# A change to a kernel

A Trainium2 kernel in Tile for eight cores. Each change is traced through the code before it is run; then its result is given, and at the end why.

## The inputs

From the reference program:

~~~python
D_MODEL = 1024
BATCH = 1
SEQ = 256
DEPTH = 2
MIX_A = 512
SGU_GROUPS = 4
SGU_DG = MIX_A // SGU_GROUPS
CHUNK = 128
N_Q_HEADS = 8
N_KV_HEADS = 2
HEAD_DIM = 64
GQ = N_Q_HEADS // N_KV_HEADS
MIX_B = N_Q_HEADS * HEAD_DIM
MIX_WIDTH = MIX_A + MIX_B
WINDOW = 128
BLOCK = 128
N_BUCKETS = 32
MAX_DISTANCE = 128
D_FF = 2816
IN_COLS = 2 * MIX_A + MIX_B + 2 * N_KV_HEADS * HEAD_DIM
EPS = 1e-6
NEG_INF = -1e30
kernel_name = "hybrid_sgu_swa_macaron_encoder"
_drawn_inputs = setup_float32
def setup_float32(seed: int = 0) -> dict:
    key = jax.random.key(0)
    ks = jax.random.split(key, 20)
    f = jnp.float32
    nrm = lambda k, shape, scale: jax.random.normal(k, shape, f) * scale
    gain = lambda k, shape: 1.0 + 0.05 * jax.random.normal(k, shape, f)
    return {
        "x": jax.random.normal(ks[0], (BATCH, SEQ, D_MODEL), f),
        "ffn1_norm": gain(ks[1], (DEPTH, D_MODEL)),
        "ffn1_w_in": nrm(ks[2], (DEPTH, D_MODEL, 2 * D_FF), D_MODEL ** -0.5),
        "ffn1_w_out": nrm(ks[3], (DEPTH, D_FF, D_MODEL), D_FF ** -0.5),
        "mix_norm": gain(ks[4], (DEPTH, D_MODEL)),
        "w_mix_in": nrm(ks[5], (DEPTH, D_MODEL, IN_COLS), D_MODEL ** -0.5),
        "sgu_norm": gain(ks[6], (DEPTH, MIX_A)),
        "sgu_w": nrm(ks[7], (DEPTH, SGU_GROUPS, CHUNK, CHUNK), 0.5 * CHUNK ** -0.5),
        "sgu_b": gain(ks[8], (DEPTH, SGU_GROUPS, CHUNK)),
        "q_norm": gain(ks[9], (DEPTH, HEAD_DIM)),
        "k_norm": gain(ks[10], (DEPTH, HEAD_DIM)),
        "sink": nrm(ks[11], (DEPTH, N_Q_HEADS), 0.5),
        "rel_bias": nrm(ks[12], (N_BUCKETS, N_Q_HEADS), 0.5),
        "w_mix_out": nrm(ks[13], (DEPTH, MIX_WIDTH, D_MODEL), MIX_WIDTH ** -0.5),
        "ffn2_norm": gain(ks[14], (DEPTH, D_MODEL)),
        "ffn2_w_in": nrm(ks[15], (DEPTH, D_MODEL, 2 * D_FF), D_MODEL ** -0.5),
        "ffn2_w_out": nrm(ks[16], (DEPTH, D_FF, D_MODEL), D_FF ** -0.5),
    }
def setup_float32(seed=0):
    import zlib
    import numpy as np
    out = dict(_drawn_inputs(seed))
    spreads = {}
    factors = {'sgu_norm': 3.929, 'q_norm': 8.0, 'k_norm': 8.0, 'sink': 8.0}
    for name, (base, spread) in spreads.items():
        noise = np.random.default_rng([zlib.crc32(name.encode()), seed]).standard_normal(out[name].shape)
        drawn = base * np.exp(spread * noise) if base else spread * noise
        out[name] = __import__('jax').numpy.asarray(drawn.astype(out[name].dtype))
    for name, factor in factors.items():
        out[name] = (out[name] * factor).astype(out[name].dtype)
    return out
def setup_inputs():
    return {k: jnp.asarray(v).astype(jnp.bfloat16) for k, v in setup_float32(0).items()}
~~~

## The kernel

This version passes the check below. Parts that the changes do not touch are left out, as marked.

~~~python
import math
import ml_dtypes
import numpy as np
from concourse import mybir
import concourse.bass as bass
BF = mybir.dt.bfloat16
HF = mybir.dt.float16
F32 = mybir.dt.float32
A = mybir.AluOpType
AF = mybir.ActivationFunctionType
AX = mybir.AxisListType
ET = mybir.EngineType
G8 = [list(range(8))]
ALL = ("core_a", "core_b", "hbm")
D = 1024
# ... lines 16 to 48 left out
def kernel(tc, ins, outs):
    nc = tc.nc
    PE, V, S, P = nc.tensor, nc.vector, nc.scalar, nc.gpsimd
# ... lines 52 to 60 left out
    ):
# ... lines 62 to 69 left out
        rs = [[rp.tile([8, 128], BF, name=f"rs{s}{h}") for h in range(2)] for s in range(5)]
        shared = [t[:] for grp in (*ra.values(), *rcs.values(), *rca.values(), rh01, rh2, *rg, *rs) for t in grp]
        cst = wp.tile([33, 512], BF, name="cst")
        ident = wp.tile([128, 128], BF, name="ident")
        identh = wp.tile([128, 128], HF, name="identh")
        idhalf = wp.tile([128, 128], HF, name="idhalf")
        identf = wp.tile([128, 128], F32, name="identf")
        ones = wp.tile([128, 128], BF, name="ones")
        blk = wp.tile([128, 128], BF, name="blk")
        ehi = wp.tile([8, 128], BF, name="ehi")
        elo = wp.tile([8, 128], BF, name="elo")
        eps1 = wp.tile([128, 1], F32, name="eps1")
        eps2 = wp.tile([128, 1], F32, name="eps2")
        xa = [wp.tile([128, 1024], BF, name=f"xa{h}") for h in range(2)]
        xo = [wp.tile([128, 128], BF, name=f"xo{h}") for h in range(2)]
        grow = wp.tile([13, 128], BF, name="grow")
        gcol = wp.tile([128, 13], F32, name="gcol")
        wg, wu, wo = {}, {}, {}
        for f, l in FF:
            wg[f, l] = wp.tile([128, 8, 352], BF, name=f"wg{f}{l}")
            wu[f, l] = wp.tile([128, 8, 352], BF, name=f"wu{f}{l}")
            wo[f, l] = wp.tile([128, 3, 1024] if (f, l) != (2, 1) else [128, 3, 8, 128], BF, name=f"wo{f}{l}")
        wm = [wp.tile([128, 8, 384], BF, name=f"wm{l}") for l in range(2)]
        wmo = [wp.tile([64, 2, 8, 128], BF, name=f"wmo{l}") for l in range(2)]
        wsn = wp.tile([128, 2, 128], BF, name="wsn")
        wsT = [wp.tile([128, 128], BF, name=f"wsT{l}") for l in range(2)]
        brow = wp.tile([1, 2, 128], BF, name="brow")
        gqr = wp.tile([2, 64], BF, name="gqr")
        gkr = wp.tile([2, 64], BF, name="gkr")
        gqk2 = wp.tile([2, 2, 64], F32, name="gqk2")
        gqkc = wp.tile([128, 2], F32, name="gqkc")
        gs = wp.tile([128, 2, 64], BF, name="gs")
        snk = wp.tile([128, 2], BF, name="snk")
# ... lines 103 to 110 stand in the diff
        def release(us, inst=None):
            debt[0] += us
            while wq and debt[0] > 0:
                c, fn = wq.pop(0)
                debt[0] -= c
                i = fn()
                if inst is not None:
                    dep(i, inst)
        def ld_in(f, l):
            w = ins[f"ffn{f}_w_in"][l, :, :]
# ... lines 121 to 123 left out
        def ld_out(f, l):
            w = ins[f"ffn{f}_w_out"][l, :, :]
            t = wo[f, l]
            for k in range(3):
                n = (128, 128, 96)[k]
                if (f, l) == (2, 1):
                    s = w[:, bass.ds(pid * 128, 128)].rearrange("(r q) d -> r q d", q=352)[:, 128 * k : 128 * k + n, :].rearrange("r p d -> p r d")
                    wq.append((1.4, lambda s=s, n=n, k=k: nc.sync.dma_start(out=t[0:n, k, :, :], in_=s)))
                else:
                    s = w[128 * k : 128 * k + n, :] if f == 1 else w[bass.ds(pid * 352 + 128 * k, n), :]
                    wq.append((0.75, lambda s=s, n=n, k=k: nc.sync.dma_start(out=t[0:n, k, :], in_=s)))
        def ld_mix(l):
            w = ins["w_mix_in"][l, :, :]
# ... lines 137 to 140 left out
            v = ins["w_mix_out"][l, :, :]
            for i in range(2):
                wq.append((0.73, lambda i=i: nc.sync.dma_start(out=wmo[l][:, i, :, :], in_=v[512 * i : 512 * i + 512, :].rearrange("(r p) d -> p r d", p=64))))
        with tc.manual_schedule(engines={ET.PE, ET.DVE, ET.Activation, ET.Pool, ET.SP}):
            ld_in(1, 0)
            ld_out(1, 0)
            ld_mix(0)
            for f, l in ((2, 0), (1, 1)):
                ld_in(f, l)
                ld_out(f, l)
# ... lines 151 to 158 stand in the diff
            S.dma_start(out=grow[9:11, :], in_=ins["mix_norm"][:, :])
            S.dma_start(out=grow[11:13, :], in_=ins["ffn2_norm"][:, :])
            release(4.2)
            for h in range(2):
                nc.sync.dma_start(out=xo[h][:], in_=x[0, 128 * h : 128 * h + 128, bass.ds(pid * 128, 128)])
            nc.sync.dma_start(out=grow[8:9, :], in_=ins["ffn1_norm"][1:2, bass.ds(pid * 128, 128)])
            release(2.2)
            P.memset(identf[:], 0.0)
# ... lines 167 to 176 stand in the diff
            V.memset(relc[32:33, :], -1.0e30)
            V.tensor_copy(ident[:], identf[:])
            V.memset(blk[:], 0.0)
            V.memset(blk[0:64, 0:64], 1.0 / 64)
            V.memset(blk[64:128, 64:128], 1.0 / 64)
            V.memset(ehi[:], EHI)
# ... lines 183 to 185 left out
            V.tensor_copy(identh[:], identf[:])
            V.tensor_scalar(out=idhalf[:], in0=identf[:], scalar1=0.5, scalar2=None, op0=A.mult)
            with tc.collective(replica_groups=G8, shared_outs=shared, sems=len(shared)) as cc:
# ... lines 189 to 193 left out
                    cc.wait_inc(s, inc, acquire=[dst])
                def a2a(dst, src):
                    xchg(dst[:], src[:], rearrange="R p S f -> S p R f")
                def ag(dst, src, pat="R p f -> S p R f"):
                    xchg(dst[:], src[:], repeat=pat)
                xin, rows, ss0 = [None, None], [None, None], [None, None]
# ... lines 200 to 219 stand in the diff
                        if pend[h]:
                            pend[h].pop(0)()
                def bc_mm(h, o):
                    if rows[h] is None:
                        PE.matmul(o, ss0[h][:].to_broadcast([128, 128]), identf[:], start=True, stop=True)
                    else:
                        PE.matmul(o, ones[0:8, :], rows[h][:], start=True, stop=True)
                def rstd1(src, name, scale, eps):
                    t = sb.tile([128, src.shape[-1]], F32, name="ln" + name, tag="ln" + name)
                    S.activation(t[:], src, AF.Ln, scale=scale, bias=eps[:])
                    return t
                def rstd2(o, t):
# ... lines 232 to 259 stand in the diff
                    uu = sb.tile([128, 3, 128], HF, name="uu", tag="uu")
                    hh = sb2.tile([128, 3, 128], HF, name="hh", tag="hh")
                    parts = [(128, slice(0, 2)), (96, slice(2, 3))]
                    def bc(n, k):
                        return ibc[0:n, :].unsqueeze(1).to_broadcast([n, k.stop - k.start, 128])
                    for n, k in parts:
                        V.tensor_tensor(out=gg[0:n, k, :], in0=(pg if k.start == 0 else pg2[:].unsqueeze(1))[:, :, :], in1=bc(n, k), op=A.mult)
                    for n, k in parts:
                        S.activation(ee[0:n, k, :], gg[0:n, k, :], AF.Exp, scale=-1.0)
                    for n, k in parts:
                        S.activation(ee[0:n, k, :], ee[0:n, k, :], AF.Ln, bias=1.0)
# ... lines 271 to 276 stand in the diff
                    return hh
# ... lines 278 to 285 stand in the diff
                            o = (o0, o1)[d // 4]
                            PE.matmul(o[:, d % 4, :], w[0:n, k, 128 * d : 128 * d + 128], hh[0:n, k, :], start=(k == 0 and d % 4 == 0), stop=(k == 2 and d % 4 == 3))
                        if k == 1:
                            mid()
                    po = sb.tile([128, 8, 128], HF, name="po", tag=f"po{h}")
                    V.tensor_copy(po[:, 0:4, :], o0[:])
                    ev = S.activation(po[:, 4:8, :], o1[:], AF.Copy)
                    a2a(ra[st][h], po)
                    release(3.2, ev)
                def finish_half(h, st, red, gi):
                    xs = sb.tile([128, 128], HF, name="xs", tag=f"xs{h}")
                    V.scalar_tensor_tensor(out=xs[:], in0=red[:], scalar=gcol[:, gi : gi + 1], in1=xg[h][:], op0=A.mult, op1=A.add)
                    ag(rg[st][h], xs)
                    xn = sb2.tile([128, 128], F32, name="xn", tag=f"xold{h}")
                    V.tensor_tensor(out=xn[:], in0=red[:], in1=xold[h][:], op=A.add)
                    sq = sb.tile([128, 128], BF, name="sq", tag=f"sq{h}")
                    S.activation(sq[:], xn[:], AF.Square)
                    xold[h] = xn
# ... lines 304 to 310 stand in the diff
                    ag(rs[st][h], row, "R p f -> S (R p) f")
                    if h == 1 and st in (0, 1, 3, 4):
                        release(4.5, ev)
                    if gi != 12:
                        ng = NEXT[gi]
# ... lines 316 to 322 stand in the diff
                    xin[h], rows[h] = rg[st][h], rs[st][h]
# ... lines 324 to 330 stand in the diff
                    return [part1, lambda: stats(h, st, box[0], gi)]
                hhs = [None, None]
# ... lines 333 to 343 stand in the diff
                    w = wo[f, l]
                    for h in range(2):
                        flush(h)
                        hh = ffn_in(h, f, l)
# ... lines 348 to 354 stand in the diff
                                PE.matmul(red[:], lt, w[0 : (128, 128, 96)[k], k, r, :], start=(k == 0 and r == 0), stop=(k == 2 and r == 7))
                        xs = sb.tile([128, 128], BF, name="xsf", tag=f"xsf{h}")
                        V.scalar_tensor_tensor(out=xs[:], in0=red[:], scalar=0.5, in1=xg[h][:], op0=A.mult, op1=A.add)
                        ag(rg[st][h], xs)
                        nc.sync.dma_start(out=out[0, 128 * h : 128 * h + 128, :], in_=rg[st][h][:].rearrange("p a b -> p (a b)"))
                def do_mix(l, st, gi):
                    pqk, pz, pzu, sm, sqk, qkT, vbt, iv, ibc, pexp, den, psc, red = ([None] * 2 for _ in range(13))
                    tt, sg, yy, rv = ([None] * 2 for _ in range(4))
                    V_ = (128, slice(0, 128))
# ... lines 364 to 373 stand in the diff
                        sqk[h] = sb.tile([128, 128], BF, name="sqk", tag=f"sqk{h}")
                        S.activation(sqk[h][:], pqk[h][:, 0:128], AF.Square)
                        for r in range(4):
                            PE.matmul(pz[h][:, 0:192], xi[:, r, :], w[:, r, 192:384], start=(r == 0), stop=False)
                        PE.matmul(s[:, 128:129], rows[h][:], ones[0:8, 0:1], start=True, stop=True)
                        bc_mm(h, s[:, 0:128])
                        q = pqk[h][:, 128:256]
                        PE.matmul(q, ehi[:], rows[h][:], start=True, stop=False)
                        PE.matmul(q, elo[:], rows[h][:], start=False, stop=False)
                        PE.matmul(q, blk[:], sqk[h][:], start=False, stop=True)
                        for r in range(4, 8):
                            PE.matmul(pz[h][:, 0:192], xi[:, r, :], w[:, r, 192:384], start=False, stop=(r == 7))
                        for r in range(8):
                            PE.matmul(pzu[h][:], w[:, r, 128:192], xi[:, r, :], start=(r == 0), stop=(r == 7))
                    def norms(h):
                        s = sm[h]
                        rqk = sb.tile([128, 128], F32, name="rqk", tag=f"rqk{h}")
                        qkT[h] = sb.tile([64, 2, 128], HF, name="qkT", tag=f"qkT{h}")
                        iv[h] = sb.tile([128, 1], F32, name="iv", tag=f"iv{h}")
                        ibc[h] = sb.tile([128, 128], HF, name="ibcm", tag=f"ibc{h}")
                        a = rstd1(s[:, 128:129], f"iv{h}", 1.0 / D, eps1)
                        b = rstd1(pqk[h][:, 128:256], f"qk{h}", 1.0, eps2)
                        rstd2(iv[h][:], a)
                        rstd2(rqk[:], b)
                        c = rstd1(s[:, 0:128], f"bc{h}", 1.0 / D, eps1)
                        rstd2(ibc[h][:], c)
                        V.scalar_tensor_tensor(out=qkT[h][:, 1, :], in0=pqk[h][64:128, 0:128], scalar=gqkc[64:128, l : l + 1], in1=rqk[64:128, :], op0=A.mult, op1=A.mult)
                        V.tensor_tensor(out=qkT[h][:, 0, :], in0=pqk[h][0:64, 0:128], in1=rqk[0:64, :], op=A.mult)
                    def zv(h):
                        V.tensor_scalar(out=zz[h][:, 0:128], in0=pz[h][:, 0:128], scalar1=iv[h][:], scalar2=None, op0=A.mult)
                        tt[h] = sb.tile([128, 256], F32, name="z2", tag=f"z2{h}")
                        sg[h] = sb.tile([128, 256], HF, name="sg", tag=f"sg{h}")
                        yy[h] = sb.tile([128, 256], HF, name="y", tag=f"y{h}")
                    def zu(h):
                        V.tensor_tensor(out=zz[h][0:64, 128:256], in0=pzu[h][:], in1=ibc[h][0:64, :], op=A.mult)
                    def vb(h):
                        vbt[h] = sb.tile([128, 64], HF, name="vbt", tag=f"vbt{h}")
                        V.tensor_scalar(out=vbt[h][:], in0=pz[h][:, 128:192], scalar1=iv[h][:], scalar2=None, op0=A.mult)
                    def z2(h, p):
                        n, c = p
                        S.activation(tt[h][0:n, c], zz[h][0:n, c], AF.Square, scale=math.sqrt(0.044715))
                    def z3(h, p):
                        n, c = p
                        V.scalar_tensor_tensor(out=tt[h][0:n, c], in0=tt[h][0:n, c], scalar=1.0, in1=zz[h][0:n, c], op0=A.add, op1=A.mult)
                    def e1(h, p):
                        n, c = p
                        S.activation(tt[h][0:n, c], tt[h][0:n, c], AF.Exp, scale=-2.0 * GC)
                    def e2(h, p):
                        n, c = p
                        S.activation(tt[h][0:n, c], tt[h][0:n, c], AF.Ln, bias=1.0)
                    def e3(h, p):
                        n, c = p
                        S.activation(sg[h][0:n, c], tt[h][0:n, c], AF.Exp, scale=-1.0)
                    def gl(h, p):
                        n, c = p
                        V.tensor_tensor(out=yy[h][0:n, c], in0=sg[h][0:n, c], in1=zz[h][0:n, c], op=A.mult)
                    ssvs, vns = [None] * 2, [None] * 2
                    def ssv(h):
                        y = yy[h]
                        ssvs[h] = sb.tile([128, 1], F32, name="ssv", tag=f"ssv{h}")
                        junk = sb.tile([128, 128], BF, name="junk", tag="junk")
                        V.scalar_tensor_tensor(out=junk[:], in0=y[:, 0:128], scalar=1.0, in1=y[:, 0:128], op0=A.mult, op1=A.mult, accum_out=ssvs[h][:])
                    def vn(h):
                        rv[h] = sb.tile([128, 1], F32, name="rv", tag=f"rv{h}")
                        rstd2(rv[h][:], rstd1(ssvs[h][:], f"rv{h}", 1.0 / 128, eps1))
# ... lines 439 to 452 stand in the diff
                            PE.matmul(psc[h][:, 128 * b : 128 * b + 128], qkT[h][:, 0, :], qkT[b][:, 1, :], start=False, stop=(b == 1))
                        nm = sb.tile([128, 1], F32, name="nm", tag=f"nm{h}")
                        V.tensor_reduce(out=nm[:], in_=psc[h][:], axis=AX.X, op=A.min)
                        pexp[h] = sb.tile([128, 257], HF, name="pexp", tag=f"pexp{h}")
                        den[h] = sb.tile([128, 1], F32, name="den", tag=f"den{h}")
                        S.activation(pexp[h][:], psc[h][:], AF.Exp, bias=nm[:], scale=-1.0, accum_out=den[h][:])
                    pn, ppT, pT = [None] * 2, [None] * 2, [None] * 2
                    def att_n(h):
                        rden = sb.tile([128, 1], F32, name="rden", tag=f"rden{h}")
# ... lines 462 to 474 stand in the diff
                    def att_o(h, pao):
                        ca = sb.tile([64, 128], HF, name="ca", tag=f"ca{h}")
                        V.tensor_copy(ca[:], pao[:])
# ... lines 478 to 484 stand in the diff
                        src = (rcs, rca)[i][st][h]
                        for r in range(8):
                            PE.matmul(red[h][:], wmo[l][:, i, r, :], src[:, r, :], start=(first and r == 0), stop=(not first and r == 7))
                    def tail(h):
                        box = []
                        return [lambda: box.append(finish_half(h, st, red[h], gi)), lambda: stats(h, st, box[0], gi)]
                    flush(0)
                    proj(0)
                    norms(0)
                    flush(1)
                    zv(0)
                    zu(0)
                    vb(0)
                    z2(0, VU)
                    z3(0, VU)
# ... lines 500 to 505 stand in the diff
                    gl(0, VU)
                    ssv(0)
                    norms(1)
                    zv(1)
                    vn(0)
                    z2(1, V_)
                    att_s(0)
                    att_s(1)
                    z3(1, V_)
# ... lines 515 to 534 stand in the diff
                    mout(0, 0)
                    mout(0, 1)
                    pend[0] = tail(0)
                    flush(0, 1)
                    gl(1, U_)
# ... lines 540 to 583 stand in the diff
                release(3)
                do_ffn(1, 0, 0, 9, extra=[setup_res, setup_mix])
                do_mix(0, 1, 11)
                do_ffn(2, 0, 2, 8)
                do_ffn(1, 1, 3, 10)
                do_mix(1, 4, 12)
                do_last()
~~~

## The check

Each version is built for the chip and then run in the instruction-level simulator with its race detector on. The run must end, and the outputs must be finite and agree with the reference within bounds. A version can fail by a data race, a semaphore race, a deadlock, NaN or inf, wrong values, a read of memory that it has not written, or a refusal by the build. The simulator fills memory that was never written with NaN and refuses most reads of bytes that still belong to an earlier tile. Tile gives a tile its slot at its first write; tiles of one tag take their slots in the order in which the code first writes them, while other ready work may be reordered; a deadlock over slots is found when the kernel is built.

## Change 1, to the kernel above

~~~diff
--- before.py
+++ after.py
@@ -103,8 +103,14 @@
         relc = wp.tile([33, 1], BF, name="relc")
         bias = [[wp.tile([128, 258], BF, name=f"bias{l}{h}") for h in range(2)] for l in range(2)]
         vb16 = wp.tile([128, 512], BF, name="vb16")
+        wz = vb16
         zz = [wp.tile([128, 256], HF, name=f"zz{h}") for h in range(2)]
         wq = []
+        def pbank(shape, dt, name, tag):
+            n = 2048 // (4 if dt == F32 else 2)
+            t = ps.tile([128, n], dt, name=name, tag=tag)
+            v = t[0 : shape[0], 0 : math.prod(shape[1:])]
+            return v if len(shape) == 2 else v.rearrange("p (a b) -> p a b", b=shape[2])
         def dep(a, b):
             tc.add_manual_dep(a.ins, b.ins.name, mybir.DependencyInfo(mybir.DependencyClass.Sync, mybir.DependencyReason.DATA), reason="pace")
         debt = [0.0]
@@ -151,8 +157,8 @@
             ld_mix(1)
             ld_in(2, 1)
             ld_out(2, 1)
-            for h in range(2):
-                nc.sync.dma_start(out=xa[h][:], in_=x[0, 128 * h : 128 * h + 128, :])
+            nc.sync.dma_start(out=xa[0][:], in_=x[0, 0:128, :])
+            S.dma_start(out=xa[1][:], in_=x[0, 128:256, :])
             S.dma_start(out=grow[0:8, :], in_=ins["ffn1_norm"][0, :].rearrange("(s p) -> s p", p=128))
             S.dma_start(out=cst[:], in_=const_d[:, :])
             S.dma_start(out=relc[0:32, :], in_=ins["rel_bias"][:, :])
@@ -167,10 +173,7 @@
             P.affine_select(out=identf[:], in_=identf[:], compare_op=A.not_equal, fill=1.0, base=0, pattern=[[-1, 128]], channel_multiplier=1)
             P.dma_start(out=gqr[:], in_=ins["q_norm"][:, :])
             P.dma_start(out=gkr[:], in_=ins["k_norm"][:, :])
-            P.dma_start(out=brow[:], in_=ins["sgu_b"][:, 0, :].unsqueeze(0))
-            P.dma_start(out=snk[:], in_=ins["sink"].rearrange("l o -> o l").partition_broadcast(128).rearrange("p o l -> p (o l)"))
-            P.dma_start(out=gs[:], in_=ins["sgu_norm"][:, :].partition_broadcast(128))
-            P.dma_start(out=wsn[:], in_=ins["sgu_w"][:, 0, :, :].rearrange("l p q -> p l q"))
+            V.memset(wz[:], 0.0)
             V.memset(ones[:], 1.0)
             V.memset(eps1[:], EPS)
             V.memset(eps2[:], EPS * EPS)
@@ -200,20 +203,24 @@
                 xold, xg = [None, None], [None, None]
                 xin0 = [wp.tile([128, 8, 128], HF, name=f"xin0{h}") for h in range(2)]
                 def init_half(h):
-                    pt = ps.tile([128, 8, 128], BF, name=f"pt{h}", tag=("o0", "o1")[h])
+                    pt = pbank([128, 8, 128], BF, name=f"pt{h}", tag=("o0", "o1")[h])
                     for r in range(8):
                         PE.transpose(pt[:, r, :], xa[h][:, 128 * r : 128 * r + 128], ident[:])
                     sq = sb.tile([128, 1024], BF, name="sq0", tag="sq0")
                     ss0[h] = sb.tile([128, 1], F32, name="ss0", tag=f"ss0{h}")
                     S.activation(sq[:], xa[h][:], AF.Square, accum_out=ss0[h][:])
                     if h == 0:
-                        pgc = ps.tile([128, 8], BF, name="pgc", tag="st")
+                        pgc = pbank([128, 8], BF, name="pgc", tag="st")
                         PE.transpose(pgc[:], grow[0:8, :], ident[0:8, 0:8])
                         V.tensor_copy(gcol[:, 0:8], pgc[:])
                     for c in range(2):
                         V.tensor_tensor(out=xin0[h][:, 4 * c : 4 * c + 4, :], in0=pt[:, 4 * c : 4 * c + 4, :], in1=gcol[:, 4 * c : 4 * c + 4].unsqueeze(2).to_broadcast([128, 4, 128]), op=A.mult)
                     xin[h] = xin0[h]
                 pend = [[], []]
+                def warm(tag, n):
+                    t = pbank([128, 512], F32, name="warm", tag=tag)
+                    for _ in range(n):
+                        PE.matmul(t[:], ident[:], wz[:], start=True, stop=True)
                 NEXT = {9: 11, 11: 8, 8: 10, 10: 12}
                 def flush(h, n=9):
                     for _ in range(n):
@@ -232,28 +239,30 @@
                     S.activation(o, t[:], AF.Exp, scale=-0.5)
                 def rstd(o, src, name, scale, eps):
                     rstd2(o, rstd1(src, name, scale, eps))
-                def ffn_in(h, f, l):
+                def ffn_in(h, f, l, mid=lambda: None):
                     xi, g_w, u_w = xin[h], wg[f, l], wu[f, l]
                     cols = [(0, 128), (128, 256), (256, 352)]
-                    pg = ps.tile([128, 2, 128], F32, name="pg", tag="g")
-                    pg2 = ps.tile([96, 128], F32, name="pg2", tag="t")
-                    pu = ps.tile([128, 2, 128], F32, name="pu", tag="u")
-                    pu2 = ps.tile([96, 128], F32, name="pu2", tag="u2")
+                    pg = pbank([128, 2, 128], F32, name="pg", tag="g")
+                    pg2 = pbank([96, 128], F32, name="pg2", tag="t")
+                    pu = pbank([128, 2, 128], F32, name="pu", tag="u")
+                    pu2 = pbank([96, 128], F32, name="pu2", tag="u2")
                     def mm(o, w, c):
                         for r in range(8):
                             PE.matmul(o, w[:, r, c[0] : c[1]], xi[:, r, :], start=(r == 0), stop=(r == 7))
                     mm(pg[:, 0, :], g_w, cols[0])
+                    if len(pend[1 - h]) == 3:
+                        flush(1 - h, 2)
+                    pbc = pbank([128, 128], F32, name="pbc", tag="st")
+                    bc_mm(h, pbc[:])
+                    ibc = sb2.tile([128, 128], HF, name="ibc", tag=f"ibc{h}")
+                    rstd(ibc[:], pbc[:], "bc", 1.0 / D, eps1)
+                    mm(pg[:, 1, :], g_w, cols[1])
+                    mm(pg2[:], g_w, cols[2])
                     if len(pend[1 - h]) == 1:
                         flush(1 - h)
-                    pbc = ps.tile([128, 128], F32, name="pbc", tag="st")
-                    bc_mm(h, pbc[:])
-                    mm(pg[:, 1, :], g_w, cols[1])
-                    mm(pg2[:], g_w, cols[2])
                     mm(pu[:, 0, :], u_w, cols[0])
                     mm(pu[:, 1, :], u_w, cols[1])
                     mm(pu2[:], u_w, cols[2])
-                    ibc = sb2.tile([128, 128], HF, name="ibc", tag=f"ibc{h}")
-                    rstd(ibc[:], pbc[:], "bc", 1.0 / D, eps1)
                     gg = sb2.tile([128, 3, 128], HF, name="gg", tag="gg")
                     ee = sb.tile([128, 3, 128], F32, name="ee", tag="ee")
                     sl = sb2.tile([128, 3, 128], HF, name="sl", tag="sl")
@@ -271,6 +280,8 @@
                     for n, k in parts:
                         S.activation(sl[0:n, k, :], ee[0:n, k, :], AF.Exp, scale=-1.0)
                     for n, k in parts:
+                        if k.start:
+                            mid()
                         V.tensor_tensor(out=uu[0:n, k, :], in0=(pu if k.start == 0 else pu2[:].unsqueeze(1))[:, :, :], in1=bc(n, k), op=A.mult)
                         V.tensor_tensor(out=sl[0:n, k, :], in0=sl[0:n, k, :], in1=gg[0:n, k, :], op=A.mult)
                         V.tensor_tensor(out=hh[0:n, k, :], in0=sl[0:n, k, :], in1=uu[0:n, k, :], op=A.mult)
@@ -278,8 +289,8 @@
                 def ffn_out(h, f, l, st, mid):
                     hh = hhs[h]
                     w = wo[f, l]
-                    o0 = ps.tile([128, 4, 128], F32, name="o0", tag="o0")
-                    o1 = ps.tile([128, 4, 128], F32, name="o1", tag="o1")
+                    o0 = pbank([128, 4, 128], F32, name="o0", tag="o0")
+                    o1 = pbank([128, 4, 128], F32, name="o1", tag="o1")
                     for k in range(3):
                         n = (128, 128, 96)[k]
                         for d in range(8):
@@ -304,7 +315,7 @@
                     return sq
                 def stats(h, st, sq, gi):
                     xn = xold[h]
-                    prow = ps.tile([1, 128], F32, name="prow", tag="st")
+                    prow = pbank([1, 128], F32, name="prow", tag="st")
                     PE.matmul(prow[:], ones[:, 0:1], sq[:], start=True, stop=True)
                     row = sb.tile([1, 128], BF, name="row", tag=f"row{h}")
                     ev = S.activation(row[:], prow[:], AF.Copy)
@@ -316,7 +327,7 @@
                         xg[h] = sb2.tile([128, 128], F32, name="xgn", tag=f"xg{h}")
                         P.tensor_scalar(out=xg[h][:], in0=xn[:], scalar1=gcol[:, ng : ng + 1], scalar2=None, op0=A.mult)
                     else:
-                        pxt = ps.tile([128, 128], F32, name="pxt", tag="st")
+                        pxt = pbank([128, 128], F32, name="pxt", tag="st")
                         PE.transpose(pxt[:], xn[:], identf[:])
                         xg[h] = sb2.tile([128, 128], F32, name="xT", tag=f"xg{h}")
                         V.tensor_copy(xg[h][:], pxt[:])
@@ -324,7 +335,7 @@
                 def reduce_to_next(h, st, gi):
                     box = []
                     def part1():
-                        red = ps.tile([128, 128], F32, name="red", tag="red")
+                        red = pbank([128, 128], F32, name="red", tag="red")
                         for s in range(8):
                             PE.matmul(red[:], idhalf[:], ra[st][h][:, s, :], start=(s == 0), stop=(s == 7))
                         box.append(finish_half(h, st, red, gi))
@@ -333,11 +344,12 @@
                 def do_ffn(f, l, st, gi, extra=()):
                     for h in range(2):
                         flush(h)
-                        hhs[h] = ffn_in(h, f, l)
+                        hhs[h] = ffn_in(h, f, l, lambda: flush(1 - h, 1))
                         if extra:
                             extra.pop(0)()
-                        flush(1 - h, 1)
                         ffn_out(h, f, l, st, lambda: flush(1 - h))
+                        if extra:
+                            extra.pop(0)()
                         pend[h] = reduce_to_next(h, st, gi)
                 def do_last():
                     f, l, st = 2, 1, 5
@@ -348,7 +360,7 @@
                         xchg(rh01[h][:], hh[:, 0:2, :], repeat="R p k f -> S p R k f")
                         xchg(rh2[h][:], hh[0:96, 2, :], repeat="R p f -> S p R f")
                     for h in range(2):
-                        red = ps.tile([128, 128], F32, name="fin", tag=("o0", "o1")[h])
+                        red = pbank([128, 128], F32, name="fin", tag=("o0", "o1")[h])
                         for k in range(3):
                             for r in range(8):
                                 lt = rh01[h][:, r, k, :] if k < 2 else rh2[h][:, r, :]
@@ -364,10 +376,10 @@
                     U_ = (64, slice(128, 256))
                     VU = (128, slice(0, 256))
                     def proj(h):
-                        pqk[h] = ps.tile([128, 256], F32, name="pqk", tag=("g", "u")[h])
-                        pz[h] = ps.tile([128, 192], F32, name="pz", tag=("u2", "t")[h])
-                        pzu[h] = ps.tile([64, 128], F32, name="pzu", tag=("t", "u2")[h])
-                        sm[h] = ps.tile([128, 132], F32, name="sm", tag=("o0", "o1")[h])
+                        pqk[h] = pbank([128, 256], F32, name="pqk", tag=("g", "u")[h])
+                        pz[h] = pbank([128, 192], F32, name="pz", tag=("u2", "t")[h])
+                        pzu[h] = pbank([64, 128], F32, name="pzu", tag=("t", "u2")[h])
+                        sm[h] = pbank([128, 132], F32, name="sm", tag=("o0", "o1")[h])
                         xi, w, s = xin[h], wm[l], sm[h]
                         for r in range(8):
                             PE.matmul(pqk[h][:, 0:128], w[:, r, 0:128], xi[:, r, :], start=(r == 0), stop=(r == 7))
@@ -439,14 +451,14 @@
                         vns[h] = sb.tile([128, 64], HF, name="vn", tag=f"vn{h}")
                         V.scalar_tensor_tensor(out=vns[h][:], in0=yy[h][:, 0:64], scalar=rv[h][:], in1=gs[:, l, :], op0=A.mult, op1=A.mult)
                     def gate(h):
-                        psg = ps.tile([64, 128], F32, name="psg", tag="st")
+                        psg = pbank([64, 128], F32, name="psg", tag="st")
                         PE.matmul(psg[:], ones[0:1, 0:64], brow[:, l, :], start=True, stop=False)
                         PE.matmul(psg[:], vns[h][:], wsT[l][:], start=False, stop=True)
                         cs = sb.tile([64, 128], HF, name="cs", tag=f"cs{h}")
                         V.tensor_tensor(out=cs[:], in0=psg[:], in1=yy[h][0:64, 128:256], op=A.mult)
                         ag(rcs[st][h], cs)
                     def att_b(h):
-                        psc[h] = ps.tile([128, 257], F32, name="psc", tag=("red", "g")[h])
+                        psc[h] = pbank([128, 257], F32, name="psc", tag=("red", "g")[h])
                         PE.matmul(psc[h][:], ident[:], bias[l][h][:, 0:257], start=True, stop=False)
                     def att_s(h):
                         for b in range(2):
@@ -462,13 +474,13 @@
                         V.reciprocal(rden[:], den[h][:])
                         pn[h] = sb.tile([128, 256], HF, name="pn", tag=f"pn{h}")
                         V.tensor_scalar(out=pn[h][:], in0=pexp[h][:, 0:256], scalar1=rden[:], scalar2=None, op0=A.mult)
-                        ppT[h] = ps.tile([128, 2, 128], HF, name="ppT", tag=("t", "u")[h])
+                        ppT[h] = pbank([128, 2, 128], HF, name="ppT", tag=("t", "u")[h])
                         for b in range(2):
                             PE.transpose(ppT[h][:, b, :], pn[h][:, 128 * b : 128 * b + 128], identh[:])
                     def att_t(h):
                         pT[h] = sb.tile([128, 2, 128], HF, name="pT", tag=f"pT{h}")
                         V.tensor_copy(pT[h][:], ppT[h][:])
-                        pao = ps.tile([64, 128], F32, name="pao", tag=("o0", "o1")[h])
+                        pao = pbank([64, 128], F32, name="pao", tag=("o0", "o1")[h])
                         for b in range(2):
                             PE.matmul(pao[:], vbt[b][:], pT[h][:, b, :], start=(b == 0), stop=(b == 1))
                         return pao
@@ -478,7 +490,7 @@
                         ag(rca[st][h], ca)
                     def mout(h, i):
                         if red[h] is None:
-                            red[h] = ps.tile([128, 128], F32, name="redm", tag=("red", "o1")[h])
+                            red[h] = pbank([128, 128], F32, name="redm", tag=("red", "o1")[h])
                             first = True
                         else:
                             first = False
@@ -500,6 +512,7 @@
                     e1(0, VU)
                     att_b(0)
                     att_b(1)
+                    warm("st", 6)
                     proj(1)
                     e2(0, VU)
                     e3(0, VU)
@@ -515,20 +528,21 @@
                     e1(1, V_)
                     e2(1, V_)
                     gate(0)
+                    warm("o0", 5)
                     att_n(0)
                     att_n(1)
                     vb(1)
                     e3(1, V_)
                     zu(1)
                     z2(1, U_)
+                    gl(1, V_)
+                    ssv(1)
+                    z3(1, U_)
                     p0 = att_t(0)
                     p1 = att_t(1)
                     att_o(0, p0)
-                    gl(1, V_)
-                    ssv(1)
+                    vn(1)
                     att_o(1, p1)
-                    z3(1, U_)
-                    vn(1)
                     e1(1, U_)
                     e2(1, U_)
                     e3(1, U_)
@@ -540,44 +554,47 @@
                     gate(1)
                     mout(1, 1)
                     flush(0)
-                    mout(1, 0)
-                    pend[1] = tail(1)
-                    flush(1, 1)
+                    pend[1] = [lambda: mout(1, 0)] + tail(1)
                 def setup_bias():
-                    pv = ps.tile([128, 512], F32, name="pv", tag="red")
+                    pv = pbank([128, 512], F32, name="pv", tag="red")
                     PE.matmul(pv[:], relc[:].to_broadcast([33, 128]), cst[:], start=True, stop=True)
                     S.activation(vb16[:], pv[:], AF.Copy, scale=-1.0)
+                    P.dma_start(out=brow[:], in_=ins["sgu_b"][:, 0, :].unsqueeze(0))
+                    P.dma_start(out=snk[:], in_=ins["sink"].rearrange("l o -> o l").partition_broadcast(128).rearrange("p o l -> p (o l)"))
+                    P.dma_start(out=wsn[:], in_=ins["sgu_w"][:, 0, :, :].rearrange("l p q -> p l q"))
+                    P.dma_start(out=gs[:], in_=ins["sgu_norm"][:, :].partition_broadcast(128))
                     P.dma_start(out=vskew[:, :], in_=vb16[:])
                     for h in range(2):
                         P.dma_start(out=bias[0][h][:, 0:256], in_=bass.AP(vskew, 255 - 128 * h, [[511, 128], [1, 256]]))
+                    for i in range(2):
+                        V.scalar_tensor_tensor(out=gqk2[:, i, :], in0=gqr[:], scalar=-0.125, in1=gkr[:], op0=A.mult, op1=A.mult)
+                pset = []
+                def setup_res():
+                    px = pbank([128, 528], BF, name="px", tag="red")
+                    PE.transpose(px[:, 512:525], grow[:], ident[0:13, 0:13])
                     for h in range(2):
-                        P.tensor_copy(bias[1][h][:, 0:256], bias[0][h][:, 0:256])
-                def setup_res():
-                    pgc = ps.tile([128, 13], BF, name="pgc2", tag="st")
-                    PE.transpose(pgc[:], grow[:], ident[0:13, 0:13])
-                    px = [ps.tile([128, 128], BF, name="px", tag=("red", "t")[h]) for h in range(2)]
-                    for h in range(2):
-                        PE.transpose(px[h][:], xo[h][:], ident[:])
-                    V.tensor_copy(gcol[:, 8:13], pgc[:, 8:13])
+                        PE.transpose(px[:, 128 * h : 128 * h + 128], xo[h][:], ident[:])
+                    for l in range(2):
+                        PE.transpose(px[:, 256 + 128 * l : 384 + 128 * l], wsn[:, l, :], ident[:])
+                    pq = pbank([128, 2], F32, name="pq", tag="t")
+                    PE.transpose(pq[:], gqk2[:].rearrange("l a b -> l (a b)"), identf[0:2, 0:2])
+                    V.tensor_copy(gcol[:, 8:13], px[:, 520:525])
+                    V.tensor_copy(gqkc[:], pq[:])
+                    pset.append(px)
+                def setup_mix():
+                    px = pset[0]
                     for h in range(2):
                         xold[h] = sb2.tile([128, 128], F32, name=f"xold{h}", tag=f"xold{h}")
-                        V.tensor_copy(xold[h][:], px[h][:])
+                        V.tensor_copy(xold[h][:], px[:, 128 * h : 128 * h + 128])
                         xg[h] = sb2.tile([128, 128], F32, name=f"xg{h}", tag=f"xg{h}")
-                        V.tensor_scalar(out=xg[h][:], in0=px[h][:], scalar1=gcol[:, 9:10], scalar2=None, op0=A.mult)
-                def setup_mix():
-                    pw = ps.tile([128, 2, 128], BF, name="pw", tag="st")
+                        V.tensor_scalar(out=xg[h][:], in0=px[:, 128 * h : 128 * h + 128], scalar1=gcol[:, 9:10], scalar2=None, op0=A.mult)
                     for l in range(2):
-                        PE.transpose(pw[:, l, :], wsn[:, l, :], ident[:])
-                    for i in range(2):
-                        V.scalar_tensor_tensor(out=gqk2[:, i, :], in0=gqr[:], scalar=-0.125, in1=gkr[:], op0=A.mult, op1=A.mult)
-                    pq = ps.tile([128, 2], F32, name="pq", tag="t")
-                    PE.transpose(pq[:], gqk2[:].rearrange("l a b -> l (a b)"), identf[0:2, 0:2])
-                    for l in range(2):
-                        V.tensor_copy(wsT[l][:], pw[:, l, :])
-                    V.tensor_copy(gqkc[:], pq[:])
+                        V.tensor_copy(wsT[l][:], px[:, 256 + 128 * l : 384 + 128 * l])
                     for h in range(2):
+                        V.tensor_copy(bias[1][h][:, 0:256], bias[0][h][:, 0:256])
                         for l in range(2):
                             V.tensor_scalar(out=bias[l][h][:, 256:257], in0=snk[:, l : l + 1], scalar1=-1.0, scalar2=None, op0=A.mult)
+                warm("red", 4)
                 init_half(0)
                 init_half(1)
                 setup_bias()
~~~

### Trace

1. The hunks, in order.
 - `wz = vb16` aliases an existing SBUF tile. `pbank` makes every PSUM tile a whole 2 KiB bank and returns a view.
 - `xa[1]` now loads from the S queue. Four P DMAs (`brow`, `snk`, `gs`, `wsn`) leave the prologue, and `V.memset(wz[:], 0.0)` enters.
 - `init_half`: `pt`, `pgc` go through `pbank`. `warm(tag, n)` is added.
 - `ffn_in`: new `mid`, a flush of two when three are pending, `pbc`/`ibc` earlier, the one-entry flush later.
 - `do_ffn`: `flush(1 - h, 1)` becomes `mid`; a second `extra.pop` follows `ffn_out`.
 - `do_mix`: `warm("st", 6)`, `warm("o0", 5)`, half-1 work reordered, `mout(1, 0)` deferred into `pend[1]`.
 - `setup_bias`/`setup_res`/`setup_mix`: the four DMAs, `gqk2`, one packed `px` in "red", `pq` in "t", and `bias[1]` copied by V. `warm("red", 4)` comes before `init_half(0)`.

2. `pbank` shapes. F32 gives n=512, 2-byte types give n=1024; both are 2048 bytes. `pt` [128,8,128] BF uses 1024 elements, exactly full. `o0` [128,4,128] F32 uses 512, full. `ppT` uses 256 of 1024 and `px` 528 of 1024. Three-dimensional shapes are regrouped with `b=shape[2]`, so `pg` becomes [p,2,128]. Uses such as `pg2[:].unsqueeze(1)` and `src.shape[-1]` act on views as on tiles. The tags seen are g, t, u, u2, o0, o1, st, red: eight, and Tile already padded PSUM tiles to one bank, so the footprint is unchanged. No SBUF tile is added.

3. Is `wz` written before `warm("red", 4)` reads it? `V.memset(wz[:], 0.0)` covers all 128x512 and precedes it; `ident` is copied from `identf` earlier too. The matmul is BF by BF into 512 F32 columns, one bank, from SBUF: legal. Later `S.activation(vb16[:], ...)` overwrites the same tile under its own handle, so Tile sees the write-after-read on PE. Later warms multiply by `vb16` with entries up to about 1e30 in size, from `relc` row 32; `ident` gives 1·x plus zeros, finite in F32, and no one reads `warm`.

4. Does a warm tile cut in on a live tile? For "st" in `do_mix`, the previous tile is `prow` (or `pxt`) from `flush(1)`, read there by `S.activation(row[:], prow[:], ...)` or `V.tensor_copy(xg[h][:], pxt[:])`; the next is `psg` of `gate(0)`. For "o0", the previous is `sm[0]`, whose reads are the two `rstd1` calls in `norms(0)`, written earlier; `pao` of `att_t(0)` is later. For "red", nothing is before it and `pv` follows. No order cycle appears: PE waits only on reads already ahead in S and V program order.

5. `setup_res` packing. `grow` [13,128] transposes to `px[:, 512:525]`; 13 is odd, and per the Trainium skill's PSUM page a 2-byte transpose zeroes the half-word after its last element. That is column 525, which nobody reads. The others land in 0:128, 128:256, 256:384, 384:512, even runs on 4-byte boundaries. These 2-byte transposes clear bank bits but never accumulate, so five in one bank do not harm each other. Reads: 520:525 into `gcol[:, 8:13]`, the same five gains as before; 0:256 into `xold`/`xg`; 256:512 into `wsT`. All match.

6. Is `px` safe in "red" until `setup_mix`? In `do_ffn(1,0,...)`, h=0: `ffn_in(0)` with `pend[1]` empty, `setup_res`, `ffn_out(0)` using o0/o1, then `setup_mix`. No "red" tile intervenes. The h=1 trip has an empty `extra`. The first `red` comes from `mid` in `ffn_in(1)`, after `px` is read and after `xold[0]`, `xg[0]` exist for `finish_half`. `pq` in "t" follows `pg2`, whose V read is inside `ffn_in(0)`.

7. Moved loads. `wsn` is written in `setup_bias` and first read in `setup_res`; `snk` in `setup_mix`; `brow`, `gs` in `do_mix`. `gqk2` is written in `setup_bias` before `pq`. `bias[1]` on V reads `bias[0]` after its DMA; both SBUF, columns 0:256. P's queue issues these DMAs without a wait on later PE work.

8. Pending lists. After `do_mix`, `pend[1]` has three: `mout(1,0)`, finish, stats; `pend[0]` is empty. In `ffn_in(0)`, length 3 flushes two, then length 1 flushes stats; `mid` finds nothing. In an ordinary h=1 trip `pend[0]` has two: neither test fires, `mid` runs part1 once (only `k.start`=2), and `ffn_out`'s mid runs stats. In `do_last` h=0 the default `mid` suffices, since the 3 and 1 tests empty `pend[1]`, setting `xin[1]` before half 1.

9. Does deferred `mout(1, 0)` keep its bank? `red[1]` lives in "o1" from `mout(1,1)`, whose r=0 has start=True; `mout(1,0)` has start=False and stop at r=7. Between them PE writes "red", "g" and "st", other banks. `finish_half(1)` reads it before `ffn_out` or "fin" takes o1.

10. "st" in `ffn_in`: `pbc` is now written and read by `rstd` before stats writes `prow`; either order has a reader ahead of the next tile. `ibc` is ready before its V uses. Could the later release in stats leave a weight unissued? The `ld_in` costs are in left-out lines; by size, near 4.2 each. Releases before `ffn_in(2,0)` total 4.2+2.2+3+3.2+3.2+4.5=20.3 against about 19 needed through `ld_out(2,0)`. Before `do_last`'s stats they total about 42 against about 40 for everything. The move looks harmless.

11. `do_mix` reorder: `gl(1,V_)`, `ssv(1)` follow `e3(1,V_)`; `z3(1,U_)` follows `z2(1,U_)` and precedes `e1(1,U_)`; `vn(1)` follows `ssv(1)` and precedes `gate(1)`.

12. Collectives: the exchange order is the same on all cores and each receive buffer is per stage and half. The sending and waiting lines are partly left out; the calls of `ag`/`a2a` themselves are not altered. A wait in `mid` is for data sent in the earlier `ffn_out`, so no cross-core cycle arises.

13. Forecast: no fault survives. The riskiest new access is `px` held in "red" across `ffn_out(0)`, closed by the second `extra.pop(0)()` standing before `pend[h] = reduce_to_next(h, st, gi)`. The version is expected to pass.

Verdict before the run: it passes the check (chance of passing: 86 in 100).

### Result

The version passed the check.

## Why change 1 passed

A near version deadlocked:

~~~text
concourse.bass_interp.DeadlockException: Deadlock detected!
Tile prow_928 (needed by I-929, InstMatmult from kernel.py::314) is waiting for a slot of tag 'st' of pool 'ps' (bufs=1); all of that tag's slots are held by pbc_910.
If the tiles on a line above must be live at the same time, raise bufs= for their tag or give some of them another tag.
Core 0, ins I-931, InstActivation from kernel.py::316 deadlocked waiting for instruction I-929, InstMatmult from kernel.py::314 to complete in instruction I-931
Core 0, ins I-932, InstRemoteDMABroadcastHostgenTriggerAnt from kernel.py::191 deadlocked waiting for instruction I-931, InstActivation from kernel.py::316 to complete in instruction I-932
[cut]
~~~

From that version to this one (the hunks that bear on the fault; 19 others are left out):

~~~diff
--- before.py
+++ after.py
@@ -248,6 +253,8 @@
                     if len(pend[1 - h]) == 3:
                         flush(1 - h, 2)
-                    pbc = ps.tile([128, 128], F32, name="pbc", tag="st")
+                    pbc = pbank([128, 128], F32, name="pbc", tag="st")
                     bc_mm(h, pbc[:])
+                    ibc = sb2.tile([128, 128], HF, name="ibc", tag=f"ibc{h}")
+                    rstd(ibc[:], pbc[:], "bc", 1.0 / D, eps1)
                     mm(pg[:, 1, :], g_w, cols[1])
                     mm(pg2[:], g_w, cols[2])
@@ -257,6 +264,4 @@
                     mm(pu[:, 1, :], u_w, cols[1])
                     mm(pu2[:], u_w, cols[2])
-                    ibc = sb2.tile([128, 128], HF, name="ibc", tag=f"ibc{h}")
-                    rstd(ibc[:], pbc[:], "bc", 1.0 / D, eps1)
                     gg = sb2.tile([128, 3, 128], HF, name="gg", tag="gg")
                     ee = sb.tile([128, 3, 128], F32, name="ee", tag="ee")
~~~

The place that broke in the near version is tag 'st' in `ffn_in`, where `pbc` and the `prow` of a flushed `stats` share one slot (the message prints `bufs=1`).

In the near version `bc_mm(h, pbc[:])` ran, then `if len(pend[1 - h]) == 1:` flushed `stats`, and only after `mm(pu2[:], u_w, cols[2])` came `rstd(ibc[:], pbc[:], "bc", 1.0 / D, eps1)`. The Activation engine therefore had `row`'s copy of `prow` ahead of the Ln that reads `pbc`. I-929 waits for `pbc_910`'s slot and I-931 waits for I-929. The Ln that would free the slot stands behind I-931. The printed part of the message does not name that Ln, but the code does: it is the only reader of `pbc`, and its matmul, `bc_mm`, stands ahead of I-929 on PE. So only its place behind I-931, in the order that `tc.manual_schedule` takes with Activation listed, can hold it.

The rule comes from the message and the code's order: where `tc.manual_schedule` fixes the engine's order and the tag has one slot, the old tile's last reader must precede, on its engine, every instruction that waits for the new tile.

This version puts `rstd` directly after `bc_mm`, before the flush. The Ln needs only an earlier matmul, so the slot frees. The kernel before change 1 was protected otherwise: it flushed `stats` before writing `pbc`.

On a chip. No chip run of this version is shown, and a pass in the simulator leaves that open.

The trace in hindsight. The forecast was right. Step 10 decided it, with "`pbc` is now written and read by `rstd` before stats writes `prow`"; step 8 supplies the trip, three pending entries after `do_mix` leaving one.

Step 4 is false in "(or `pxt`) from `flush(1)`": `pxt` needs `gi` 12, while `flush(1)` in the two `do_mix` calls carries 9 and 10, so only `prow` comes before.

Step 9 is false in "PE writes "red", "g" and "st"": between `mout(1, 1)` and `mout(1, 0)` stand only `prow` (and `pxt` when `gi` is 12) in "st" and `pg` in "g"; "red" is not written.

Step 10's needs, about 19 and 40, rest on left-out costs; its release totals 20.3 and 42 recount. Step 12 rests partly on left-out lines. The pass settles both doubts for the simulator only.

To carry over. When, under `tc.manual_schedule`, a change moves a flush between the write and the read of a tile, check each single-slot tag that the flushed code also uses: the old tile's last reader must stand, in its engine's program order, ahead of any instruction that depends on the new tile.
